# A change to a kernel

A Trainium2 kernel in raw Bass. Each change is traced through the code before it is run; then its result is given, and at the end why.

## The inputs

From the reference program:

~~~python
D_MODEL = 1024
BATCH = 1
SEQ = 2048
DEPTH = 1
CHUNK = 64
EPS = 1e-6
GLA_HEADS = 4
GLA_DK = D_MODEL // 2 // GLA_HEADS
GLA_DV = D_MODEL // GLA_HEADS
GLA_RANK = 16
GLA_TAU = 16.0
SWA_HD = 64
SWA_HEADS = D_MODEL // SWA_HD
SWA_KV_HEADS = max(SWA_HEADS // 8, 1)
WINDOW = 128
WINDOW_CHUNKS = max(WINDOW // CHUNK, 1)
ROPE_THETA = 10000.0
GLA_QK = GLA_HEADS * GLA_DK
GLA_V = GLA_HEADS * GLA_DV
SWA_Q = SWA_HEADS * SWA_HD
SWA_KV = SWA_KV_HEADS * SWA_HD
SPLITS = (GLA_QK, GLA_QK, GLA_V, GLA_RANK, GLA_V, SWA_Q, SWA_KV, SWA_KV, SWA_Q, D_MODEL, D_MODEL)
D_IN = GLA_QK + GLA_QK + GLA_V + GLA_RANK + GLA_V + SWA_Q + SWA_KV + SWA_KV + SWA_Q + D_MODEL + D_MODEL
kernel_name = "hybrid_gla_swa_sink_gated_merge"
_drawn_inputs = setup_inputs
def setup_inputs(seed: int = 0) -> dict:
    key = jax.random.key(seed)
    ks = jax.random.split(key, 16)
    f32 = jnp.float32
    x = jax.random.normal(ks[0], (BATCH, SEQ, D_MODEL), f32)
    offset = jax.random.randint(ks[1], (BATCH, 1), 0, 4096, dtype=jnp.int32)
    positions = (offset + jnp.arange(SEQ, dtype=jnp.int32)[None, :]).astype(jnp.int32)
    g_pre = 1.0 + 0.02 * jax.random.normal(ks[2], (DEPTH, D_MODEL), f32)
    w_in = jax.random.normal(ks[3], (DEPTH, D_MODEL, D_IN), f32) * D_MODEL ** -0.5
    w_decay_up = jax.random.normal(ks[4], (DEPTH, GLA_RANK, GLA_QK), f32) * GLA_RANK ** -0.5
    b_decay_up = 0.1 * jax.random.normal(ks[5], (DEPTH, GLA_QK), f32)
    g_gla = 1.0 + 0.02 * jax.random.normal(ks[6], (DEPTH, GLA_HEADS, GLA_DV), f32)
    attn_sinks = 0.5 * jax.random.normal(ks[7], (DEPTH, SWA_HEADS), f32)
    w_branch_gla = jax.random.normal(ks[8], (DEPTH, GLA_V, D_MODEL), f32) * GLA_V ** -0.5
    w_branch_swa = jax.random.normal(ks[9], (DEPTH, SWA_Q, D_MODEL), f32) * SWA_Q ** -0.5
    b_merge = 0.02 * jax.random.normal(ks[10], (DEPTH, 2 * D_MODEL), f32)
    w_out = jax.random.normal(ks[11], (DEPTH, D_MODEL, D_MODEL), f32) * D_MODEL ** -0.5
    g_post = 1.0 + 0.02 * jax.random.normal(ks[12], (DEPTH, D_MODEL), f32)
    return {"x": x, "positions": positions, "g_pre": g_pre, "w_in": w_in,
            "w_decay_up": w_decay_up, "b_decay_up": b_decay_up, "g_gla": g_gla,
            "attn_sinks": attn_sinks, "w_branch_gla": w_branch_gla, "w_branch_swa": w_branch_swa,
            "b_merge": b_merge, "w_out": w_out, "g_post": g_post}
def setup_inputs(seed=0):
    import zlib
    import numpy as np
    out = dict(_drawn_inputs(seed))
    spreads = {}
    factors = {'g_gla': 3.944, 'attn_sinks': 8.0, 'b_merge': 8.0, 'g_post': 4.081}
    for name, (base, spread) in spreads.items():
        noise = np.random.default_rng([zlib.crc32(name.encode()), seed]).standard_normal(out[name].shape)
        drawn = base * np.exp(spread * noise) if base else spread * noise
        out[name] = __import__('jax').numpy.asarray(drawn.astype(out[name].dtype))
    for name, factor in factors.items():
        out[name] = (out[name] * factor).astype(out[name].dtype)
    return out
~~~

## The kernel

This version passes the check below. Parts that the changes do not touch are left out, as marked.

~~~python
import numpy as np
import concourse.bass as bass
from concourse import mybir
from contextlib import ExitStack
P = 128
D = 1024
SEQ = 2048
TB = 512
NB = SEQ // TB
NT = TB // P
KD = D // P
CW = 256
HEADS_A, DK, DV = 4, 128, 256
CH = 64
HD = 64
GH = 8
RANK = 16
TAU = 16.0
EPS = 1e-6
NEG = -1e30
CHUNKS = ([("lr", 0), ("qA", 0), ("vA", 0), ("kA", 0), ("vA", 1), ("qA", 1), ("vA", 2), ("kA", 1),
           ("vA", 3), ("zA", 0), ("zA", 1), ("zA", 2), ("kvB", 0), ("qB", 0), ("qB", 1), ("zA", 3),
# ... lines 23 to 27 left out
NC = len(CHUNKS)
TOKEN_MAJOR = ("kA", "vA", "kvB", "qB", "out")
UNITS = [(2 * c + j, kind, idx, j) for c, (kind, idx) in enumerate(CHUNKS) for j in range(2)
         if not (kind == "lr" and j)]
NU = len(UNITS)
SLOTS = 2 * NC
UNIT_AT = {u: (kind, idx, j) for u, kind, idx, j in UNITS}
FREED_BY_ACT = [u for u, kind, _, _ in UNITS if kind in ("lr", "qA", "mA", "mB", "out")]
FREED_BY_DVE = [u for u, kind, _, _ in UNITS if kind not in ("lr", "qA", "mA", "mB", "out")]
SCRATCH_USERS = [u for u, kind, _, _ in UNITS if kind in ("kA", "zA", "zB", "kvB", "qB")]
NEWTON = 3
NPB = 3
DVE_HALVES = [(2, 0), (2, 1), (13, 1), (NC + 1, 1)]
POOL_HALVES = [(c, half) for c in range(2, NC + 2) for half in range(2) if (c, half) not in DVE_HALVES]
UNIT_LIST = [u for u, _, _, _ in UNITS]
def unit_no(u):
    return UNIT_LIST.index(u) + 1
def dve_no(u):
    return FREED_BY_DVE.index(u) + 1
def act_no(u):
    return FREED_BY_ACT.index(u) + 1
def scratch_no(u):
    return SCRATCH_USERS.index(u) + 1
def of_kind(*kinds):
    return [u for u, kind, _, _ in UNITS if kind in kinds]
Z_UNITS = of_kind("zA", "zB")
V_UNITS, Q_UNITS, K_UNITS = of_kind("vA"), of_kind("qA"), of_kind("kA")
M_UNITS, YB_UNITS = of_kind("mA", "mB"), of_kind("yB")
ROPE_UNITS = of_kind("kvB", "qB")
OUT_UNITS = of_kind("out")
LOGITS = {3: (0, 1), 5: (2, 3)}
LOGIT_BANK = [0, 3, 4, 0]
SUFFIX = {5: (0, 1), 7: (2, 3)}
SUFFIX_BANK = [1, 3, 1, 3]
UPD = {8 + n: n for n in range(16)}
READ = {9 + n: n for n in range(16)}
OTR = {u: e for e, u in enumerate(of_kind("zA"))}
OTR_BANK = [3, 4, 3, 4, 3, 4, 2, 3]
KTR = 28
QTR = {32 + 3 * s: s for s in range(8)}
SCORE = {33 + 3 * s: s for s in range(8)}
PTR = {35 + 3 * s: s for s in range(8)}
PV = {36 + 3 * s: s for s in range(8)}
Y_SPLIT = {u + 1: (e,) for e, u in enumerate(YB_UNITS[:-1])}
Y_SPLIT[YB_UNITS[-1]] = (KD - 2, KD - 1)
XSTAT = {66 + t: t for t in range(NT)}
XRSTD = 70
XNORM = {71 + t: t for t in range(NT)}
XTR = {76 + g: (2 * g, 2 * g + 1) for g in range(4)}
def two_pi_parts(n):
    rest, parts = 2 * np.pi, []
    for _ in range(n - 1):
        unit = 2.0 ** (np.floor(np.log2(abs(rest))) - 6)
        part = float(np.round(rest / unit) * unit)
        parts.append(part)
        rest -= part
    return parts + [float(np.float32(rest))]
CONST_COLS = dict(ident=128, later=128, chunk_of=2, bias_row=1, one=1,
                  half_pi=1, inv_freq=32)
def const_array():
    c = {k: np.zeros((P, n), np.float32) for k, n in CONST_COLS.items()}
    r = np.arange(P)
    c["ident"][r, r] = 1
    c["later"][:] = (r[:, None] > r[None, :]) & (r[:, None] // CH == r[None, :] // CH)
    c["chunk_of"][r, r // CH] = 1
    c["bias_row"][2 * RANK] = 1
    c["one"][:] = 1
    c["half_pi"][:] = np.pi / 2
    c["inv_freq"][:] = (10000.0 ** (-np.arange(HD // 2) / (HD // 2))).astype(np.float32)
    return np.concatenate(list(c.values()), axis=1)
class Count:
    def __init__(self, sem, per_block, unit=1, done_before=0):
        self.sem, self.per, self.unit, self.done_before = sem, per_block, unit, done_before
    def credit(self, eng):
        if self.per > self.done_before:
            eng.sem_inc(self.sem, (self.per - self.done_before) * self.unit)
    def at(self, i, n):
        return i * (self.per * self.unit) + (self.per + n) * self.unit
def build(nc, x, w, w_decay, pos, cols, sinks, gpost, consts, out):
    f32, f32r, i32 = mybir.dt.float32, mybir.dt.float32r, mybir.dt.int32
    ALU, ACT, AX = mybir.AluOpType, mybir.ActivationFunctionType, mybir.AxisListType
    ds = bass.ds
    with ExitStack() as ctx:
        place = {"at": (nc.sbuf_base + 31) // 32 * 32}
        def region(nbytes):
            at = place["at"]
            place["at"] = at + nbytes
            return at
        def tile(name, shape, dt=f32, at=None):
            nbytes = 4 * int(np.prod(shape[1:]))
            return nc.alloc_sbuf_tensor_at(name, list(shape), dt,
                                           offset=region((nbytes + 31) // 32 * 32) if at is None else at)
# ... lines 120 to 124 left out
        at = region(2 * KD * TB * 4)
        g_hi = tile("g_hi", [P, KD, TB], f32r, at)
        g_lo = tile("g_lo", [P, KD, TB], f32r, at + KD * TB * 4)
        x_res = tile("x_res", [P, NT, D], f32, at)
        K1 = 1024
        at = region(40 * K1)
# ... lines 131 to 139 left out
        at = region(KD * TB * 4)
        oa = tile("oa", [P, NT, D], f32, at)
        y_sum = tile("y_sum", [P, KD, TB], f32, at)
        rows = tile("rows", [P, NT, D], f32, at)
        at = region(16 * K1)
# ... lines 145 to 151 left out
        x_in = tile("x_in", [P, NT, D], f32, at)
        at = region(8 * K1)
# ... lines 154 to 157 left out
        at = region(8 * K1)
        scratch = [[tile(f"scratch{s}{j}", [P, TB], f32, at + (4 * s + 2 * j) * K1) for j in range(2)]
                   for s in range(2)]
        pos_i = tile("pos_i", [P, NB * NT], i32, at + 6 * K1)
        pos_f = tile("pos_f", [P, NB * NT], f32, at + 7 * K1)
# ... lines 163 to 169 left out
        gpost_sb = tile("gpost_sb", [P, D])
        wdecay_sb = tile("wdecay_sb", [64, HEADS_A * DK])
        const_sb = tile("const_sb", [P, sum(CONST_COLS.values())])
        cols_sb = tile("cols_sb", [P, 32])
        half_bm = tile("half_bm", [P, 16])
        quarter_g = tile("quarter_g", [P, 8])
        sink_sb = tile("sink_sb", [P, 16])
# ... lines 177 to 181 left out
        x_stat = tile("row_stat", [P, NT, 2, 6])
        x_sm = tile("row_terms", [P, 10, NT])
# ... lines 184 to 187 left out
        ang, turns = scratch[0]
        r_abs = scratch[1][0]
        cs, col = {}, 0
# ... lines 191 to 193 left out
        pu = [ctx.enter_context(nc.psum_tensor(f"pu{b}", [P, TB], f32)) for b in range(NPB)]
        pm = [ctx.enter_context(nc.psum_tensor(f"pm{b}", [P, TB], f32)) for b in range(5)]
        def count(name, per, unit=1, done_before=0):
            return Count(ctx.enter_context(nc.semaphore(name)), per, unit, done_before)
        def plain(name):
            return ctx.enter_context(nc.semaphore(name))
        const_in = plain("const_in")
        raw_in = [count(f"raw_in{h}", NC, 16, 2) for h in range(2)]
        x_in_ok = count("x_in_ok", NT, 16, NT)
        x_res_ok = count("x_res_ok", NT, 16)
        stored = count("stored", NT, 16, NT)
# ... lines 205 to 231 left out
        y_hi_ok = count("y_hi_ok", KD)
        h_hi_ok = count("h_hi_ok", KD, done_before=KD)
        trig_ok = plain("trig_ok")
        w_lo_dve_ok = count("w_lo_dve_ok", len(DVE_HALVES), done_before=1)
        freed_dve = count("freed_dve", len(FREED_BY_DVE))
        RSTD_LINKS = 4 + 2 + 3 * NEWTON
        ROW_LINKS = 1 + RSTD_LINKS
        dve_seq = count("dve_seq", (3 + HEADS_A) * ROW_LINKS + 2 + 6 * 8 + 4,
                        done_before=ROW_LINKS + 2)
        abs_ok = count("abs_ok", NT)
        log_a_ok = count("log_a_ok", NT)
        state_ok = count("state_ok", 32)
# ... lines 244 to 248 left out
        sink_d_ok = count("sink_d_ok", 8)
        p_norm_ok = count("p_norm_ok", 8)
        pt_odd_ok = count("pt_odd_ok", 8)
        x_norm_ok = count("x_norm_ok", NT, done_before=NT)
        y_sum_ok = count("y_sum_ok", KD)
        o_scaled_ok = count("o_scaled_ok", NT)
        o_dve_ok = count("o_dve_ok", 2)
        h_lo_ok = count("h_lo_ok", KD, done_before=KD)
        prep_ok = plain("prep_ok")
        w_lo_ok = count("w_lo_ok", len(POOL_HALVES), done_before=3)
        scratch_free = count("scratch_free", len(SCRATCH_USERS))
        y_lo_ok = count("y_lo_ok", KD)
        o_pool_ok = count("o_pool_ok", 2)
        zeroed = plain("zeroed")
        ACT_COUNTS = [w_hi_ok, freed_act, act_seq, softplus_ok, decay_ok, v_hi_ok, kd_hi_ok,
                      oa_ok, z_tanh_ok, g_hi_ok, k_odd_ok, q_t_ok, p_exp_ok,
                      pt_even_ok, ob_ok, y_hi_ok, h_hi_ok]
        DVE_COUNTS = [w_lo_dve_ok, freed_dve, dve_seq, abs_ok, log_a_ok, state_ok, oa_norm_ok, gated_ok,
                      k_even_ok, v_even_ok, shift_ok, sink_d_ok, p_norm_ok, pt_odd_ok,
                      x_norm_ok, y_sum_ok, o_scaled_ok, o_dve_ok, h_lo_ok]
        PE_COUNTS = [unit_done, logits_ok, suffix_ok, upd_ok, read_ok, otr_ok, ktr_ok, qtr_ok,
                     score_ok, ptr_ok, pv_ok, xtr_ok]
        POOL_COUNTS = [w_lo_ok, scratch_free, y_lo_ok, o_pool_ok, stored]
        SP_COUNTS = raw_in + [x_in_ok, x_res_ok]
        def w_half_no(c, half):
            return 2 * c + half - 3
        def lo_part(c, half):
            made = (c + NC if c < 2 else c, half)
            halves, owner = (DVE_HALVES, w_lo_dve_ok) if made in DVE_HALVES else (POOL_HALVES, w_lo_ok)
            return owner, halves.index(made) + 1 - (len(halves) if c < 2 else 0)
        def as_f32(ap):
            return ap.bitcast(f32)
        block = ctx.enter_context(nc.Block())
        @block.sync
        def _(sp):
            for c in SP_COUNTS:
                c.credit(sp)
            def load_w(c, half):
                sp.dma_start(w_raw[half][:, :, :], w[c, :, half * (KD // 2):(half + 1) * (KD // 2), :]) \
                  .then_inc(raw_in[half].sem, 16)
            def load_x(dst, at, c):
                for t in range(NT):
                    sp.dma_start(dst[:, t, :], x[ds(at + t * P, P), :]).then_inc(c.sem, 16)
            load_x(x_in, 0, x_in_ok)
            for dst, src in ((const_sb, consts), (cols_sb, cols)):
                sp.dma_start(dst[:, :], src).then_inc(const_in, 16)
            for half in range(2):
                load_w(0, half)
            for half in range(2):
                own, n = lo_part(NC, half)
                sp.wait_ge(own.sem, own.at(-1, n))
                load_w(1, half)
            with sp.Fori(0, NB) as i:
                for c in range(2, NC + 2):
                    for half in range(2):
                        own, n = lo_part(c - 1, half)
                        sp.wait_ge(own.sem, own.at(i, n))
                        load_w(c % NC, half)
                    if c == 32:
                        sp.wait_ge(pv_ok.sem, pv_ok.at(i, 8))
                        load_x(x_in, ((i + 1) % NB) * TB, x_in_ok)
                    if c == 39:
                        sp.wait_ge(unit_done.sem, unit_done.at(i, unit_no(75)))
                        load_x(x_res, i * TB, x_res_ok)
            for c in raw_in + [x_in_ok, x_res_ok, stored]:
                sp.wait_ge(c.sem, c.at(NB - 1, c.per))
        @block.tensor
        def _(pe):
# ... lines 317 to 319 left out
            def passes(a_hi, a_lo, b_hi, b_lo):
                return ((a_hi, b_hi), (a_hi, b_lo), (a_lo, b_hi))
            def x_transpose(i, k):
                if k >= 4:
                    pe.wait_ge(h_lo_ok.sem, h_lo_ok.at(i, k - 3))
                for t in range(NT):
                    last = tr(pm[k % 4][:, t * P:(t + 1) * P], x_in[:, t, k * P:(k + 1) * P], cs["ident"])
                last.then_inc(xtr_ok.sem, 1)
            def unit(i, u):
# ... lines 329 to 340 left out
                own, c_free = ((FREED_BY_ACT, freed_act) if prev in FREED_BY_ACT
                               else (FREED_BY_DVE, freed_dve))
                pe.wait_ge(c_free.sem, c_free.at(i, own.index(prev) + 1 - (len(own) if back else 0)))
                if kind in ("yA", "yB"):
                    if idx == 0 and j == 0:
# ... lines 346 to 373 left out
            def logits(i, t):
                pe.wait_ge(freed_act.sem, freed_act.at(i, 1))
                if t == 3:
                    pe.wait_ge(log_a_ok.sem, log_a_ok.at(i, 1))
                mm(pm[LOGIT_BANK[t]][:, :], lr_t[0:64, t * P:(t + 1) * P], wdecay_sb[:, :],
                   start=True, stop=True).then_inc(logits_ok.sem, 1)
            def suffix(i, t):
                pe.wait_ge(log_a_ok.sem, log_a_ok.at(i, t + 1))
                if t >= 2:
                    pe.wait_ge(decay_ok.sem, decay_ok.at(i, t - 1))
                g = log_a[t % 2]
                mm(pm[SUFFIX_BANK[t]][:, :], cs["later"], g[:, :], start=True, stop=True)
                for h in range(HEADS_A):
                    o = (t * HEADS_A + h) * 2
                    last = mm(pm[2][:, o:o + 2], g[:, h * DK:(h + 1) * DK], cs["chunk_of"],
                              start=True, stop=True)
                last.then_inc(suffix_ok.sem, 1)
# ... lines 391 to 405 left out
            def read_state(i, n):
                h, t = divmod(n, NT)
                pe.wait_ge(state_ok.sem, state_ok.at(i, 2 * n + 2))
                if t == 0:
                    pe.wait_ge(freed_act.sem, freed_act.at(i, act_no(Q_UNITS[h])))
                if n:
                    pe.wait_ge(oa_ok.sem, oa_ok.at(i, n))
                for c, s in enumerate((s_mid[:, :], state[:, h, :])):
                    tok = slice(t * P + c * CH, t * P + (c + 1) * CH)
                    last = mm(pm[2][c * CH:(c + 1) * CH, 0:DV], q_a[h // 2][:, h % 2, tok], s,
                              start=True, stop=True)
                last.then_inc(read_ok.sem, 1)
            def o_transpose(i, e):
                pe.wait_ge(oa_norm_ok.sem, oa_norm_ok.at(i, NT * (e // 2 + 1)))
                if e == 6:
                    pe.wait_ge(oa_ok.sem, oa_ok.at(i, 16))
                elif e >= 2:
                    pe.wait_ge(gated_ok.sem, gated_ok.at(i, e - 1))
                for t in range(NT):
                    last = tr(pm[OTR_BANK[e]][:, t * P:(t + 1) * P], oa[:, t, e * P:(e + 1) * P],
                              cs["ident"])
                last.then_inc(otr_ok.sem, 1)
            def k_transpose(i):
                pe.wait_ge(scratch_free.sem, scratch_free.at(i, scratch_no(25)))
                pe.wait_ge(state_ok.sem, state_ok.at(i, 32))
                for g in range(2):
                    for t in range(NT):
                        last = tr(pm[g][:, t * P:(t + 1) * P],
                                  k_rope[:, t, g, :, :].rearrange("p a b -> p (a b)"), cs["ident"])
                    last.then_inc(ktr_ok.sem, 1)
            def q_transpose(i, s):
                g, t = divmod(s, NT)
                if t == 0:
                    pe.wait_ge(scratch_free.sem, scratch_free.at(i, scratch_no(29 + 6 * g)))
                if s == 0:
                    pe.wait_ge(gated_ok.sem, gated_ok.at(i, 6))
                else:
                    pe.wait_ge(q_t_ok.sem, q_t_ok.at(i, s))
                for e in range(4):
                    last = tr(pm[4][:, e * P:(e + 1) * P],
                              q_rope[:, t, (4 * g + e) * P:(4 * g + e + 1) * P], cs["ident"])
                last.then_inc(qtr_ok.sem, 1)
            def scores_wait(i, s):
                pe.wait_ge(q_t_ok.sem, q_t_ok.at(i, s + 1))
                if s == 0:
                    pe.wait_ge(k_even_ok.sem, k_even_ok.at(i, 3))
                    pe.wait_ge(k_odd_ok.sem, k_odd_ok.at(i, 2))
                    pe.wait_ge(gated_ok.sem, gated_ok.at(i, 7))
                    mm(pm[1][:, 0:2], cs["ident"], cs["chunk_of"], start=True, stop=True)
                else:
                    pe.wait_ge(pt_even_ok.sem, pt_even_ok.at(i, s))
                    pe.wait_ge(pt_odd_ok.sem, pt_odd_ok.at(i, s))
            def scores(i, s):
                g, t = divmod(s, NT)
                q = q_t[s % 2]
                for par in range(2):
                    dims = slice(par * HD, (par + 1) * HD)
                    for c, keys in enumerate((k_even, k_odd)):
                        rows_ = slice(c * CH, (c + 1) * CH)
                        for e in range(4):
                            last = mm(pm[1 + par][rows_, e * P:(e + 1) * P],
                                      q[dims, e, rows_], keys[dims, g, t, :],
                                      start=True, stop=True)
                last.then_inc(score_ok.sem, 1)
            def p_transpose(i, s):
                pe.wait_ge(p_norm_ok.sem, p_norm_ok.at(i, s + 1))
                for hh in range(GH):
                    last = tr(pm[1 + hh // 4][:, (hh % 4) * P:(hh % 4 + 1) * P],
                              prob[s % 2][:, hh, :], cs["ident"])
                last.then_inc(ptr_ok.sem, 1)
# ... lines 476 to 488 left out
                                  prob_t[:, par * 4:(par + 1) * 4, c * CH:(c + 1) * CH],
                                  start=True, stop=True)
                last.then_inc(pv_ok.sem, 1)
            pe.wait_ge(const_in, 32)
            pe.wait_ge(x_norm_ok.sem, x_norm_ok.at(-1, NT))
            for k in range(KD):
                x_transpose(-1, k)
            pe.wait_ge(zeroed, 4)
            pe.wait_ge(stored.sem, stored.at(-1, NT))
            with pe.Fori(0, NB) as i:
                for u in range(SLOTS):
# ... lines 500 to 523 left out
                    if u in XTR:
                        if XTR[u][0] == 0:
                            pe.wait_ge(x_norm_ok.sem, x_norm_ok.at(i, NT))
                            pe.wait_ge(ob_ok.sem, ob_ok.at(i, 8))
                        for k in XTR[u]:
# ... lines 529 to 532 left out
        def _(act):
            for c in ACT_COUNTS:
                c.credit(act)
            A = nc.scalar.activation
            seq = {"n": 0}
            def link(i, ins):
                seq["n"] += 1
                ins.then_inc(act_seq.sem, 1)
                act.wait_ge(act_seq.sem, act_seq.at(i, seq["n"]))
            def split_w(i, c, half):
                act.wait_ge(raw_in[half].sem, raw_in[half].at(i, c - 1))
                act.wait_ge(unit_done.sem, unit_done.at(i, unit_no(2 * c - 3) if c > 2 else c - 1))
                ks = slice(half * (KD // 2), (half + 1) * (KD // 2))
                A(w_hi[c % 2][:, ks, :], w_raw[half][:, :, :], ACT.Copy).then_inc(w_hi_ok.sem, 1)
            def x_split(i, k):
                act.wait_ge(xtr_ok.sem, xtr_ok.at(i, k + 1))
                A(h_hi[:, k, :], pm[k % 4][:, :], ACT.Copy, scale=cols_sb[:, k:k + 1]) \
                    .then_inc(h_hi_ok.sem, 1)
            for c in (NC, NC + 1):
                for half in range(2):
                    split_w(-1, c, half)
            act.wait_ge(const_in, 32)
            for k in range(KD):
                x_split(-1, k)
            act.wait_ge(prep_ok, ROPE_PREP)
            A(sin[:, :, :].rearrange("p a b -> p (a b)"), ang[:, :], ACT.Sin).then_inc(trig_ok, 1)
            A(cos[:, :, :].rearrange("p a b -> p (a b)"), r_abs[:, :], ACT.Sin, scale=-1.0,
              bias=cs["half_pi"]).then_inc(trig_ok, 1)
            with act.Fori(0, NB) as i:
                seq["n"] = 0
                for u in range(SLOTS):
# ... lines 564 to 581 left out
                    if u in READ:
                        h, t = divmod(READ[u], NT)
                        act.wait_ge(read_ok.sem, read_ok.at(i, READ[u] + 1))
                        if READ[u] == 0:
                            act.wait_ge(stored.sem, stored.at(i, 0))
                        A(oa[:, t, h * DV:(h + 1) * DV], pm[2][:, 0:DV], ACT.Copy).then_inc(oa_ok.sem, 1)
                    if u == KTR:
                        for g in range(2):
# ... lines 590 to 650 left out
                    elif kind == "kA":
# ... lines 652 to 654 left out
                        A(kd_hi[:, 2 * j:2 * j + 2, :].rearrange("p a b -> p (a b)"), pair[0][:, :],
                          ACT.Copy).then_inc(kd_hi_ok.sem, 1)
                    elif kind in ("zA", "zB"):
                        act.wait_ge(scratch_free.sem, scratch_free.at(i, scratch_no(u) - 2))
                        A(pair[0][:, :], bank[:, :], ACT.Tanh, scale=0.5).then_inc(z_tanh_ok.sem, 1)
                    elif kind in ("mA", "mB"):
                        m = M_UNITS.index(u)
# ... lines 662 to 675 left out
        def _(dve):
            for c in DVE_COUNTS:
                c.credit(dve)
            V = nc.vector
            seq = {"n": 0}
            def link(i, ins):
                seq["n"] += 1
                ins.then_inc(dve_seq.sem, 1)
                dve.wait_ge(dve_seq.sem, dve_seq.at(i, seq["n"]))
            def split_w(i, c, half):
                if (c, half) not in DVE_HALVES:
                    return
                dve.wait_ge(w_hi_ok.sem, w_hi_ok.at(i, w_half_no(c, half)))
                ks = slice(half * (KD // 2), (half + 1) * (KD // 2))
                V.tensor_tensor(w_lo[c % 2][:, ks, :], w_raw[half][:, :, :], as_f32(w_hi[c % 2][:, ks, :]),
                                ALU.subtract).then_inc(w_lo_dve_ok.sem, 1)
            def row_stats(i, stat, src, t, half):
                ins = V.bn_stats(stat[:, t, half, :], src[:, t, half * 512:(half + 1) * 512])
                if t == NT - 1 and half:
                    link(i, ins)
            def row_mean(i, stat, sm, width):
                tiles = stat.shape[1]
                v = stat[:, :, :, :].rearrange("p t h (e c) -> p (t h e) c", c=3)
                flat = sm[:, :, :].rearrange("p a b -> p (a b)")
                n = v.shape[1]
                link(i, V.tensor_tensor(flat[:, 0:n], v[:, :, 1], v[:, :, 1], ALU.mult))
                link(i, V.scalar_tensor_tensor(flat[:, n:2 * n], flat[:, 0:n], float(width * tiles // n),
                                               v[:, :, 2], ALU.mult, ALU.add))
                link(i, V.reduce_sum(sm[:, 8, :], flat[:, n:2 * n].rearrange("p (t e) -> p t e", t=tiles),
                                     AX.X))
                link(i, V.tensor_scalar(sm[:, 9, :], sm[:, 8, :], 1.0 / width, EPS, ALU.mult, ALU.add))
            def row_rstd(i, sm):
                bits = sm[:, :, :].bitcast(i32)
                link(i, V.tensor_scalar(bits[:, 0, :], bits[:, 9, :], 1, None, ALU.arith_shift_right))
                link(i, V.tensor_scalar(bits[:, 5, :], bits[:, 0, :], -1, 0x5F3759DF, ALU.mult, ALU.add))
                for _ in range(NEWTON):
                    link(i, V.scalar_tensor_tensor(sm[:, 2, :], sm[:, 5, :], -0.5, sm[:, 9, :],
                                                   ALU.mult, ALU.mult))
                    link(i, V.tensor_tensor(sm[:, 3, :], sm[:, 2, :], sm[:, 5, :], ALU.mult))
                    link(i, V.scalar_tensor_tensor(sm[:, 5, :], sm[:, 3, :], 1.5, sm[:, 5, :],
                                                   ALU.add, ALU.mult))
            def x_norm(i, t):
                V.tensor_scalar(x_in[:, t, :], x_in[:, t, :], x_sm[:, 5, t:t + 1], None, ALU.mult) \
                    .then_inc(x_norm_ok.sem, 1)
            def x_split(i, k):
                dve.wait_ge(h_hi_ok.sem, h_hi_ok.at(i, k + 1))
                V.scalar_tensor_tensor(h_lo[:, k, :], pm[k % 4][:, :], cols_sb[:, k:k + 1],
                                       as_f32(h_hi[:, k, :]), ALU.mult, ALU.subtract) \
                    .then_inc(h_lo_ok.sem, 1)
            seq["n"] = dve_seq.per - dve_seq.done_before
            dve.wait_ge(const_in, 32)
            dve.wait_ge(x_in_ok.sem, x_in_ok.at(-1, NT))
            for t in range(NT):
                for half in range(2):
                    row_stats(-1, x_stat, x_in, t, half)
            row_mean(-1, x_stat, x_sm, D)
            row_rstd(-1, x_sm)
            for t in range(NT):
                x_norm(-1, t)
            split_w(-1, NC + 1, 1)
            for k in range(KD):
                x_split(-1, k)
            link(-1, V.tensor_scalar(quarter_g[:, :], cols_sb[:, 8:16], 0.25, None, ALU.mult))
            seq["n"] += 1
            assert seq["n"] == dve_seq.per, seq
            V.tensor_scalar(half_bm[:, :], cols_sb[:, 16:32], 0.5, None, ALU.mult) \
                .then_inc(dve_seq.sem, 1)
            prep = {"n": 0}
            dve.wait_ge(stored.sem, stored.at(-1, NT))
            def step(ins):
                prep["n"] += 1
                ins.then_inc(prep_ok, 1)
                dve.wait_ge(prep_ok, prep["n"])
            a3 = ang[:, :].rearrange("p (t f) -> p t f", t=NB * NT)
            step(V.tensor_copy(pos_f[:, :], pos_i[:, :]))
            step(V.tensor_tensor(a3, pos_f[:, :].unsqueeze(2).broadcast_to([P, NB * NT, HD // 2]),
                                 cs["inv_freq"].unsqueeze(1).broadcast_to([P, NB * NT, HD // 2]), ALU.mult))
            magic = float(1.5 * 2 ** 23)
            for scale, parts in ((4096.0, 6), (1.0, 6)):
                step(V.tensor_scalar(turns[:, :], ang[:, :], float(1 / (2 * np.pi * scale)), magic,
                                     ALU.mult, ALU.add))
                step(V.tensor_scalar(turns[:, :], turns[:, :], -magic, scale, ALU.add, ALU.mult))
                for part in two_pi_parts(parts):
                    step(V.scalar_tensor_tensor(ang[:, :], turns[:, :], -part, ang[:, :],
                                                ALU.mult, ALU.add))
            step(V.tensor_scalar(ang[:, :], ang[:, :], 3.1415925, -3.1415925, ALU.min, ALU.max))
            step(V.scalar_tensor_tensor(r_abs[:, :], ang[:, :], -1.0, ang[:, :], ALU.mult, ALU.max))
            assert prep["n"] == ROPE_PREP
            dve.wait_ge(trig_ok, 2)
            dve.wait_ge(zeroed, 4)
            def rope(i, u):
                kind, idx, j = UNIT_AT[u]
                heads = 2 if kind == "kvB" else CW // HD
                r_cos, r_sin = scratch[SCRATCH_USERS.index(u) % 2]
                for a in range(2):
                    o = pu[u % NPB][:, a * CW:a * CW + heads * HD].rearrange("p (h e) -> p h e", e=HD // 2)
                    oh = pu[u % NPB][:, a * CW:a * CW + heads * HD] \
                        .rearrange("p (h x e) -> p h x e", x=2, e=HD // 2)
                    dst = slice(a * CW, a * CW + heads * HD)
                    table = ds(i * NT + (2 * j + a), 1)
                    V.tensor_tensor(r_cos[:, dst].rearrange("p (h e) -> p h e", e=HD // 2), o,
                                    cos[:, table, :].broadcast_to([P, 2 * heads, HD // 2]), ALU.mult)
                    d = r_sin[:, dst].rearrange("p (h x e) -> p h x e", x=2, e=HD // 2)
                    for x_ in range(2):
                        last = V.tensor_tensor(d[:, :, x_, :], oh[:, :, 1 - x_, :],
                                               sin[:, table, :].broadcast_to([P, heads, HD // 2]), ALU.mult)
                return last
            with dve.Fori(0, NB) as i:
                seq["n"] = 0
                for u in range(SLOTS):
                    if u >= 2:
                        split_w(i, u // 2 + 1, u % 2)
                    if u == SLOTS - 1:
                        split_w(i, NC + 1, 1)
                    if u in LOGITS:
                        for t in LOGITS[u]:
                            logit = pm[LOGIT_BANK[t]]
                            dve.wait_ge(logits_ok.sem, logits_ok.at(i, t + 1))
# ... lines 794 to 805 left out
                    if u in UPD:
# ... lines 807 to 812 left out
                        V.scalar_tensor_tensor(s_mid[:, :], state[:, h, :], decay_s[:, t, h, 0:1],
                                               pm[0][:, 0:DV], ALU.mult, ALU.add).then_inc(state_ok.sem, 1)
                        dve.wait_ge(state_ok.sem, state_ok.at(i, 2 * n + 1))
                        V.scalar_tensor_tensor(state[:, h, :], s_mid[:, :], decay_s[:, t, h, 1:2],
                                               pm[1][:, 0:DV], ALU.mult, ALU.add).then_inc(state_ok.sem, 1)
                    if u - 1 in READ:
                        h, t = divmod(READ[u - 1], NT)
# ... lines 820 to 928 left out
                    elif kind in ("zA", "zB"):
                        dve.wait_ge(z_tanh_ok.sem, z_tanh_ok.at(i, Z_UNITS.index(u) + 1))
                        V.scalar_tensor_tensor(pair[0][:, :], pair[0][:, :], 1.0, bank[:, :],
                                               ALU.add, ALU.mult).then_inc(free, 1)
                    elif kind == "yA":
                        e = 2 * idx + j
                        dve.wait_ge(freed_act.sem, freed_act.at(i, act_no(u - 2)))
                        dve.wait_ge(unit_done.sem, unit_done.at(i, unit_no(u)))
                        V.scalar_tensor_tensor(y_sum[:, e, :], gate[e % 4][:, :], 1.0, bank[:, :],
                                               ALU.add, ALU.mult).then_inc(free, 1)
                    elif kind == "yB":
                        e = 2 * idx + j
# ... lines 941 to 943 left out
                        V.scalar_tensor_tensor(gt[:, :], gt[:, :], 1.0, bank[:, :],
                                               ALU.add, ALU.mult).then_inc(free, 1)
                        dve.wait_ge(freed_dve.sem, freed_dve.at(i, dve_no(u)))
                        V.tensor_tensor(y_sum[:, e, :], y_sum[:, e, :], gt[:, :], ALU.add) \
# ... lines 948 to 963 left out
                    elif kind == "out":
# ... lines 965 to 969 left out
                        if idx == 3:
# ... lines 971 to 973 left out
                            for t in range(2):
                                r = rows[:, 2 * j + t, :]
                                V.scalar_tensor_tensor(r, r, o_sm[j][:, 5, t:t + 1], gpost_sb[:, :],
                                                       ALU.mult, ALU.mult).then_inc(o_scaled_ok.sem, 1)
                            dve.wait_ge(x_res_ok.sem, x_res_ok.at(i, NT))
                            dve.wait_ge(o_scaled_ok.sem, o_scaled_ok.at(i, 2 * j + 2))
                            V.tensor_tensor(r, r, x_res[:, 2 * j + 1, :], ALU.add).then_inc(o_dve_ok.sem, 1)
            assert seq["n"] == dve_seq.per, seq
        @block.gpsimd
        def _(pool):
            for c in POOL_COUNTS:
                c.credit(pool)
            G = nc.gpsimd
            TT = G.tensor_tensor
            def split_w(i, c, half):
                if (c, half) in DVE_HALVES:
                    return
                pool.wait_ge(w_hi_ok.sem, w_hi_ok.at(i, w_half_no(c, half)))
                ks = slice(half * (KD // 2), (half + 1) * (KD // 2))
                if c == NC:
                    own = slice(RANK, 2 * RANK)
                    TT(w_hi[0][:, ks, own], w_raw[half][:, :, own], as_f32(w_hi[0][:, ks, own]),
                       ALU.subtract).then_inc(w_lo_ok.sem, 1)
                else:
                    TT(w_lo[c % 2][:, ks, :], w_raw[half][:, :, :], as_f32(w_hi[c % 2][:, ks, :]),
                       ALU.subtract).then_inc(w_lo_ok.sem, 1)
            def add_rows(i, j):
                pool.wait_ge(x_res_ok.sem, x_res_ok.at(i, NT))
                pool.wait_ge(o_scaled_ok.sem, o_scaled_ok.at(i, 2 * j + 1))
                TT(rows[:, 2 * j, :], rows[:, 2 * j, :], x_res[:, 2 * j, :], ALU.add) \
                    .then_inc(o_pool_ok.sem, 1)
            def store_rows(i, j):
                pool.wait_ge(o_pool_ok.sem, o_pool_ok.at(i, j + 1))
                pool.wait_ge(o_dve_ok.sem, o_dve_ok.at(i, j + 1))
                for t in (2 * j, 2 * j + 1):
                    pool.dma_start(out[ds(i * TB + t * P, P), :], rows[:, t, :]).then_inc(stored.sem, 16)
            for dst, src in ((wdecay_sb, w_decay), (pos_i, pos), (sink_sb, sinks), (gpost_sb, gpost)):
                pool.dma_start(dst[:, :], src).then_inc(stored.sem, 16)
            G.memset(state[:, :, :], 0.0).then_inc(zeroed, 1)
            G.memset(k_odd[:, :, :, :], 0.0).then_inc(zeroed, 1)
            G.memset(v_odd[:, :, :], 0.0).then_inc(zeroed, 1)
# ... lines 1015 to 1018 left out
            with pool.Fori(0, NB) as i:
                for u in range(SLOTS):
                    if u >= 2:
                        split_w(i, u // 2 + 1, u % 2)
                    if u - 1 in Z_UNITS:
                        _, idx, j = UNIT_AT[u - 1]
                        e = 2 * idx + j
                        pool.wait_ge(g_hi_ok.sem, g_hi_ok.at(i, Z_UNITS.index(u - 1) + 1))
                        TT(g_lo[:, e, :], scratch[SCRATCH_USERS.index(u - 1) % 2][0][:, :],
                           as_f32(g_hi[:, e, :]), ALU.subtract).then_inc(scratch_free.sem, 1)
                    for e in Y_SPLIT.get(u, ()):
                        pool.wait_ge(y_hi_ok.sem, y_hi_ok.at(i, e + 1))
                        TT(y_lo[:, e, :], y_sum[:, e, :], as_f32(y_hi[:, e, :]), ALU.subtract) \
                            .then_inc(y_lo_ok.sem, 1)
# ... lines 1033 to 1038 left out
                    if kind == "kA":
                        pool.wait_ge(kd_hi_ok.sem, kd_hi_ok.at(i, K_UNITS.index(u) + 1))
                        rows_ = slice(2 * j, 2 * j + 2)
                        TT(kd_lo[:, rows_, :].rearrange("p a b -> p (a b)"), pair[0][:, :],
                           as_f32(kd_hi[:, rows_, :].rearrange("p a b -> p (a b)")), ALU.subtract) \
                            .then_inc(done, 1)
                    elif kind in ("kvB", "qB"):
                        pool.wait_ge(freed_dve.sem, freed_dve.at(i, dve_no(u)))
                        r_cos, r_sin = pair
                        if kind == "qB":
# ... lines 1049 to 1071 left out
ROPE_PREP = 2 + 2 * (2 + 6) + 2
INS = ["x", "w", "w_decay", "pos", "cols", "sinks", "gpost", "consts"]
def kernel(x, positions, g_pre, w_in, w_decay_up, b_decay_up, g_gla, attn_sinks,
# ... lines 1075 to 1081 left out
        src, col = {"yA": (wa, 0), "yB": (wb, 0), "out": (wo, 0)}.get(kind, (w_in, first.get(kind)))
        width = RANK if kind == "lr" else CW
        part = src[:, col + idx * CW:col + idx * CW + width]
        part = part.reshape(KD, P, width).transpose(1, 0, 2)
# ... lines 1086 to 1088 left out
    w_decay = np.zeros((64, HEADS_A * DK), np.float32)
    w_decay[:2 * RANK] = np.tile(np.asarray(w_decay_up)[0], (2, 1))
    w_decay[2 * RANK] = np.asarray(b_decay_up)[0]
    cols = np.concatenate([np.asarray(a)[0].reshape(-1, P).T for a in (g_pre, g_gla, b_merge)], axis=1)
    sinks = np.asarray(attn_sinks)[0].reshape(2, 4, 2).transpose(0, 2, 1).reshape(1, 16)
# ... lines 1094 to 1101 left out
    args = [nc.dram_tensor(f"in_{n}", arrays[n].shape, mybir.dt.from_np(arrays[n].dtype),
                           kind="ExternalInput").ap() for n in INS]
    out = nc.dram_tensor("out_y", (SEQ, D), mybir.dt.float32, kind="ExternalOutput").ap()
# ... lines 1105 to 1108 left out
~~~

## The check

Each version is built for the chip and then run in the instruction-level simulator with its race detector on. The run must end, and the outputs must be finite and agree with the reference within bounds. A version can fail by a data race, a semaphore race, a deadlock, NaN or inf, wrong values, a read of memory that it has not written, or a refusal by the build. The simulator fills memory that was never written with NaN and refuses most reads of bytes that still belong to an earlier tile.

## Change 1, to the kernel above

~~~diff
--- before.py
+++ after.py
@@ -232,12 +232,14 @@
         y_hi_ok = count("y_hi_ok", KD)
         h_hi_ok = count("h_hi_ok", KD, done_before=KD)
         trig_ok = plain("trig_ok")
+        x_square_ok = plain("x_square_ok")
+        x_norm_act_ok = plain("x_norm_act_ok")
         w_lo_dve_ok = count("w_lo_dve_ok", len(DVE_HALVES), done_before=1)
         freed_dve = count("freed_dve", len(FREED_BY_DVE))
         RSTD_LINKS = 4 + 2 + 3 * NEWTON
         ROW_LINKS = 1 + RSTD_LINKS
         dve_seq = count("dve_seq", (3 + HEADS_A) * ROW_LINKS + 2 + 6 * 8 + 4,
-                        done_before=ROW_LINKS + 2)
+                        done_before=RSTD_LINKS - 4 + 2)
         abs_ok = count("abs_ok", NT)
         log_a_ok = count("log_a_ok", NT)
         state_ok = count("state_ok", 32)
@@ -249,12 +251,13 @@
         sink_d_ok = count("sink_d_ok", 8)
         p_norm_ok = count("p_norm_ok", 8)
         pt_odd_ok = count("pt_odd_ok", 8)
-        x_norm_ok = count("x_norm_ok", NT, done_before=NT)
+        x_norm_ok = count("x_norm_ok", NT, done_before=2)
         y_sum_ok = count("y_sum_ok", KD)
         o_scaled_ok = count("o_scaled_ok", NT)
         o_dve_ok = count("o_dve_ok", 2)
         h_lo_ok = count("h_lo_ok", KD, done_before=KD)
         prep_ok = plain("prep_ok")
+        x_rstd_ok = plain("x_rstd_ok")
         w_lo_ok = count("w_lo_ok", len(POOL_HALVES), done_before=3)
         scratch_free = count("scratch_free", len(SCRATCH_USERS))
         y_lo_ok = count("y_lo_ok", KD)
@@ -289,9 +292,9 @@
             def load_x(dst, at, c):
                 for t in range(NT):
                     sp.dma_start(dst[:, t, :], x[ds(at + t * P, P), :]).then_inc(c.sem, 16)
+            for dst, src in ((const_sb, consts), (cols_sb, cols), (pos_i, pos)):
+                sp.dma_start(dst[:, :], src).then_inc(const_in, 16)
             load_x(x_in, 0, x_in_ok)
-            for dst, src in ((const_sb, consts), (cols_sb, cols)):
-                sp.dma_start(dst[:, :], src).then_inc(const_in, 16)
             for half in range(2):
                 load_w(0, half)
             for half in range(2):
@@ -489,8 +492,9 @@
                                   prob_t[:, par * 4:(par + 1) * 4, c * CH:(c + 1) * CH],
                                   start=True, stop=True)
                 last.then_inc(pv_ok.sem, 1)
-            pe.wait_ge(const_in, 32)
+            pe.wait_ge(const_in, 48)
             pe.wait_ge(x_norm_ok.sem, x_norm_ok.at(-1, NT))
+            pe.wait_ge(x_norm_act_ok, 2)
             for k in range(KD):
                 x_transpose(-1, k)
             pe.wait_ge(zeroed, 4)
@@ -548,10 +552,19 @@
                 act.wait_ge(xtr_ok.sem, xtr_ok.at(i, k + 1))
                 A(h_hi[:, k, :], pm[k % 4][:, :], ACT.Copy, scale=cols_sb[:, k:k + 1]) \
                     .then_inc(h_hi_ok.sem, 1)
-            for c in (NC, NC + 1):
-                for half in range(2):
-                    split_w(-1, c, half)
-            act.wait_ge(const_in, 32)
+            act.wait_ge(x_in_ok.sem, x_in_ok.at(-1, NT))
+            for t in range(NT):
+                A(rows[:, t, :], x_in[:, t, :], ACT.Square, accum_out=x_sm[:, 8, t:t + 1]) \
+                    .then_inc(x_square_ok, 1)
+            for half in range(2):
+                split_w(-1, NC, half)
+            act.wait_ge(x_rstd_ok, 1)
+            for t in (2, 3):
+                A(x_in[:, t, :], x_in[:, t, :], ACT.Copy, scale=x_sm[:, 5, t:t + 1]) \
+                    .then_inc(x_norm_act_ok, 1)
+            for half in range(2):
+                split_w(-1, NC + 1, half)
+            act.wait_ge(const_in, 48)
             for k in range(KD):
                 x_split(-1, k)
             act.wait_ge(prep_ok, ROPE_PREP)
@@ -704,16 +717,25 @@
                 link(i, V.reduce_sum(sm[:, 8, :], flat[:, n:2 * n].rearrange("p (t e) -> p t e", t=tiles),
                                      AX.X))
                 link(i, V.tensor_scalar(sm[:, 9, :], sm[:, 8, :], 1.0 / width, EPS, ALU.mult, ALU.add))
-            def row_rstd(i, sm):
+            def row_rstd(i, sm, done=None):
                 bits = sm[:, :, :].bitcast(i32)
                 link(i, V.tensor_scalar(bits[:, 0, :], bits[:, 9, :], 1, None, ALU.arith_shift_right))
                 link(i, V.tensor_scalar(bits[:, 5, :], bits[:, 0, :], -1, 0x5F3759DF, ALU.mult, ALU.add))
-                for _ in range(NEWTON):
+                for step in range(NEWTON):
                     link(i, V.scalar_tensor_tensor(sm[:, 2, :], sm[:, 5, :], -0.5, sm[:, 9, :],
                                                    ALU.mult, ALU.mult))
                     link(i, V.tensor_tensor(sm[:, 3, :], sm[:, 2, :], sm[:, 5, :], ALU.mult))
-                    link(i, V.scalar_tensor_tensor(sm[:, 5, :], sm[:, 3, :], 1.5, sm[:, 5, :],
-                                                   ALU.add, ALU.mult))
+                    ins = V.scalar_tensor_tensor(sm[:, 5, :], sm[:, 3, :], 1.5, sm[:, 5, :],
+                                                 ALU.add, ALU.mult)
+                    if done is not None and step == NEWTON - 1:
+                        ins.then_inc(done, 1)
+                    else:
+                        link(i, ins)
+            def add_rows(i, j):
+                dve.wait_ge(x_res_ok.sem, x_res_ok.at(i, NT))
+                dve.wait_ge(o_scaled_ok.sem, o_scaled_ok.at(i, 2 * j + 2))
+                r = rows[:, 2 * j + 1, :]
+                V.tensor_tensor(r, r, x_res[:, 2 * j + 1, :], ALU.add).then_inc(o_dve_ok.sem, 1)
             def x_norm(i, t):
                 V.tensor_scalar(x_in[:, t, :], x_in[:, t, :], x_sm[:, 5, t:t + 1], None, ALU.mult) \
                     .then_inc(x_norm_ok.sem, 1)
@@ -722,45 +744,51 @@
                 V.scalar_tensor_tensor(h_lo[:, k, :], pm[k % 4][:, :], cols_sb[:, k:k + 1],
                                        as_f32(h_hi[:, k, :]), ALU.mult, ALU.subtract) \
                     .then_inc(h_lo_ok.sem, 1)
+            a3 = ang[:, :].rearrange("p (t f) -> p t f", t=NB * NT)
+            magic = float(1.5 * 2 ** 23)
+            prep = {"n": 0}
+            def step(ins):
+                prep["n"] += 1
+                ins.then_inc(prep_ok, 1)
+                dve.wait_ge(prep_ok, prep["n"])
+            def whole_turns(scale):
+                step(V.tensor_scalar(turns[:, :], ang[:, :], float(1 / (2 * np.pi * scale)), magic,
+                                     ALU.mult, ALU.add))
+                step(V.tensor_scalar(turns[:, :], turns[:, :], -magic, scale, ALU.add, ALU.mult))
+            def take_turns(parts):
+                for part in parts:
+                    step(V.scalar_tensor_tensor(ang[:, :], turns[:, :], -part, ang[:, :],
+                                                ALU.mult, ALU.add))
+            parts = two_pi_parts(6)
             seq["n"] = dve_seq.per - dve_seq.done_before
-            dve.wait_ge(const_in, 32)
-            dve.wait_ge(x_in_ok.sem, x_in_ok.at(-1, NT))
-            for t in range(NT):
-                for half in range(2):
-                    row_stats(-1, x_stat, x_in, t, half)
-            row_mean(-1, x_stat, x_sm, D)
-            row_rstd(-1, x_sm)
-            for t in range(NT):
+            dve.wait_ge(const_in, 48)
+            step(V.tensor_copy(pos_f[:, :], pos_i[:, :]))
+            step(V.tensor_tensor(a3, pos_f[:, :].unsqueeze(2).broadcast_to([P, NB * NT, HD // 2]),
+                                 cs["inv_freq"].unsqueeze(1).broadcast_to([P, NB * NT, HD // 2]), ALU.mult))
+            whole_turns(4096.0)
+            take_turns(parts)
+            whole_turns(1.0)
+            take_turns(parts[0:1])
+            dve.wait_ge(x_square_ok, NT)
+            link(-1, V.tensor_scalar(x_sm[:, 9, :], x_sm[:, 8, :], 1.0 / D, EPS, ALU.mult, ALU.add))
+            row_rstd(-1, x_sm, x_rstd_ok)
+            dve.wait_ge(x_rstd_ok, 1)
+            for t in range(2):
                 x_norm(-1, t)
+            take_turns(parts[1:3])
             split_w(-1, NC + 1, 1)
             for k in range(KD):
                 x_split(-1, k)
+            take_turns(parts[3:6])
+            step(V.tensor_scalar(ang[:, :], ang[:, :], 3.1415925, -3.1415925, ALU.min, ALU.max))
+            step(V.scalar_tensor_tensor(r_abs[:, :], ang[:, :], -1.0, ang[:, :], ALU.mult, ALU.max))
+            assert prep["n"] == ROPE_PREP
             link(-1, V.tensor_scalar(quarter_g[:, :], cols_sb[:, 8:16], 0.25, None, ALU.mult))
             seq["n"] += 1
             assert seq["n"] == dve_seq.per, seq
             V.tensor_scalar(half_bm[:, :], cols_sb[:, 16:32], 0.5, None, ALU.mult) \
                 .then_inc(dve_seq.sem, 1)
-            prep = {"n": 0}
             dve.wait_ge(stored.sem, stored.at(-1, NT))
-            def step(ins):
-                prep["n"] += 1
-                ins.then_inc(prep_ok, 1)
-                dve.wait_ge(prep_ok, prep["n"])
-            a3 = ang[:, :].rearrange("p (t f) -> p t f", t=NB * NT)
-            step(V.tensor_copy(pos_f[:, :], pos_i[:, :]))
-            step(V.tensor_tensor(a3, pos_f[:, :].unsqueeze(2).broadcast_to([P, NB * NT, HD // 2]),
-                                 cs["inv_freq"].unsqueeze(1).broadcast_to([P, NB * NT, HD // 2]), ALU.mult))
-            magic = float(1.5 * 2 ** 23)
-            for scale, parts in ((4096.0, 6), (1.0, 6)):
-                step(V.tensor_scalar(turns[:, :], ang[:, :], float(1 / (2 * np.pi * scale)), magic,
-                                     ALU.mult, ALU.add))
-                step(V.tensor_scalar(turns[:, :], turns[:, :], -magic, scale, ALU.add, ALU.mult))
-                for part in two_pi_parts(parts):
-                    step(V.scalar_tensor_tensor(ang[:, :], turns[:, :], -part, ang[:, :],
-                                                ALU.mult, ALU.add))
-            step(V.tensor_scalar(ang[:, :], ang[:, :], 3.1415925, -3.1415925, ALU.min, ALU.max))
-            step(V.scalar_tensor_tensor(r_abs[:, :], ang[:, :], -1.0, ang[:, :], ALU.mult, ALU.max))
-            assert prep["n"] == ROPE_PREP
             dve.wait_ge(trig_ok, 2)
             dve.wait_ge(zeroed, 4)
             def rope(i, u):
@@ -787,6 +815,7 @@
                         split_w(i, u // 2 + 1, u % 2)
                     if u == SLOTS - 1:
                         split_w(i, NC + 1, 1)
+                        add_rows(i, 0)
                     if u in LOGITS:
                         for t in LOGITS[u]:
                             logit = pm[LOGIT_BANK[t]]
@@ -975,9 +1004,8 @@
                                 r = rows[:, 2 * j + t, :]
                                 V.scalar_tensor_tensor(r, r, o_sm[j][:, 5, t:t + 1], gpost_sb[:, :],
                                                        ALU.mult, ALU.mult).then_inc(o_scaled_ok.sem, 1)
-                            dve.wait_ge(x_res_ok.sem, x_res_ok.at(i, NT))
-                            dve.wait_ge(o_scaled_ok.sem, o_scaled_ok.at(i, 2 * j + 2))
-                            V.tensor_tensor(r, r, x_res[:, 2 * j + 1, :], ALU.add).then_inc(o_dve_ok.sem, 1)
+                            if j == 1:
+                                add_rows(i, j)
             assert seq["n"] == dve_seq.per, seq
         @block.gpsimd
         def _(pool):
@@ -1007,8 +1035,10 @@
                 pool.wait_ge(o_dve_ok.sem, o_dve_ok.at(i, j + 1))
                 for t in (2 * j, 2 * j + 1):
                     pool.dma_start(out[ds(i * TB + t * P, P), :], rows[:, t, :]).then_inc(stored.sem, 16)
-            for dst, src in ((wdecay_sb, w_decay), (pos_i, pos), (sink_sb, sinks), (gpost_sb, gpost)):
-                pool.dma_start(dst[:, :], src).then_inc(stored.sem, 16)
+            for dst, src in ((wdecay_sb[:, :], w_decay), (sink_sb[:, :], sinks),
+                             (gpost_sb[:, 0:D // 2], gpost[:, 0:D // 2]),
+                             (gpost_sb[:, D // 2:D], gpost[:, D // 2:D])):
+                pool.dma_start(dst, src).then_inc(stored.sem, 16)
             G.memset(state[:, :, :], 0.0).then_inc(zeroed, 1)
             G.memset(k_odd[:, :, :, :], 0.0).then_inc(zeroed, 1)
             G.memset(v_odd[:, :, :], 0.0).then_inc(zeroed, 1)
~~~

### Trace

**Step 1. The hunks.**
- Counts: new `x_square_ok`, `x_norm_act_ok`, `x_rstd_ok`. The `done_before` of `dve_seq` becomes `RSTD_LINKS - 4 + 2`, that of `x_norm_ok` becomes 2.
- SP: `const_in` now covers consts, cols and pos (48), issued before x.
- PE: waits `const_in` 48 and `x_norm_act_ok` 2.
- ACT: `Square` of x into `rows` with `accum_out=x_sm[:, 8, t]`, and normalises tiles 2 and 3. Chunk NC+1 is split later.
- DVE: `row_rstd` gets `done`; `add_rows` becomes a function; rope preparation is interleaved with the x prologue; bn_stats leaves the prologue; `add_rows(i, 0)` moves to slot SLOTS-1.
- Pool: pos leaves the prologue DMAs, gpost comes in two halves.

**Step 2. dve_seq.** RSTD_LINKS = 4+2+9 = 15, so done_before = 13. Prologue increments: mean 1, `row_rstd` 2+9-1 = 10, `quarter_g` 1, `half_bm` 1, total 13. `seq["n"]` starts at per-13 and reaches per at the assert. Loop calls pass no `done` and still make 11 links each. The DVE tail adds no link. Counts agree.

**Step 3. x_norm_ok.** Credit 4-2 = 2, plus two DVE increments = 4. PE waits `at(-1, 4)` = -4+8 = 4. The ACT tiles are covered by `pe.wait_ge(x_norm_act_ok, 2)`. Both engines' writes to `x_in` therefore precede the transposes.

**Step 4. Rope preparation count.** ROPE_PREP = 2+2*8+2 = 20. New order: 2, `whole_turns` 2, parts 6, `whole_turns` 2, parts 1+2+3, clamp and abs 2, total 20. Slices 0:1, 1:3, 3:6 cover six parts once, and `turns` is not rewritten between them. Each step waits for its own increment. The loop variable `step` in `row_rstd` is local to that function, so the closure `step` survives.

**Step 5. pos.** Who writes `pos_i` before `tensor_copy(pos_f, pos_i)`? SP's third DMA. DVE waits `const_in` 48, the full count of three DMAs. The Trainium skill, "DMA: Bandwidth & Descriptors", states that only the full increment proves landing; 48 is reachable only when all three are complete. `pos_i` at 6K, `pos_f` at 7K, `ang` 0-2K, `turns` 2-4K, `r_abs` 4-6K do not overlap.

**Step 6. stored.** per 4, done_before 4, credit 0. Pool issues wdecay, sink and two gpost halves: 64. Waits on `stored.at(-1, NT)` = 64 hold. The gpost halves, columns 0:512 and 512:1024, cover the tile.

**Step 7. Square.** ACT waits `x_in_ok.at(-1, 4)` = 64 = four loads. Output goes to `rows`, 16 KiB, sharing bytes with `oa` and `y_sum`; no printed prologue instruction uses them. The first loop writer is ACT's `oa` copy. Is that ordered after Square? DVE waits `x_square_ok` 4, later increments `prep_ok`, and ACT waits `prep_ok` 20 before the loop. Ordered. Both operands are SBUF fp32 and the accumulator output is one fp32 column, which the skill's ScalarE page lists as a feature of ACTIVATE.

**Step 8. x_sm.** DVE reads columns `[:, 8, :]` after `x_square_ok` 4, so all four sums exist. It writes row 9 with a link; `row_rstd` reads only 9, 0, 5, 2, 3, each written first. The last Newton result increments `x_rstd_ok`; ACT and DVE both wait for it before reading row 5 as a scalar. This satisfies the skill's VectorE warning that a `[P,1]` scalar needs a semaphore even on the same engine. bn_stats is gone, yet sum of squares / D + EPS is the same mean of squares.

**Step 9. Removed `x_in_ok` wait on DVE.** `x_norm` rewrites `x_in` tiles 0 and 1. DVE is behind `x_square_ok`, which follows ACT's `x_in_ok` wait and ACT's reads. ACT's in-place write of tiles 2 and 3 also comes after `x_rstd_ok`, so its own Squares are complete. The later loop write of `x_sm` row 5 follows ACT's read through `x_norm_act_ok`, PE, `xtr_ok`, `h_hi_ok`.

**Step 10. Prologue deadlock.** ACT: Squares, split NC (raw count 41), wait rstd, norm, split NC+1 (42). SP loads chunk 1 after Pool's lo halves of NC, which need only ACT's split NC, placed before the rstd wait. DVE needs consts and Squares to give rstd; its `split_w(-1, NC + 1, 1)` comes after. No cycle. The `w_hi_ok` order (42,0), (42,1), (43,0), (43,1) is kept. PSUM banks in `x_split` keep PE → ACT → DVE through `xtr_ok`, `h_hi_ok`, `h_lo_ok`.

**Step 11. The moved addition.** Taking 42 chunks from the kinds in SPLITS plus yA, yB and out, SLOTS = 84. If the last out chunk is last in order, slot 82 scales rows 0 and 1 (`o_scaled_ok` 2); slot 83 runs `add_rows(i, 0)`, waiting for `at(i, 2)`, then slot 83's own body adds row 3. Increments of `o_dve_ok` remain two per block, in order.

**Step 12. Can Pool's store block it?** `add_rows(i, 0)` now stands behind `split_w(i, 43, 1)`, which needs `w_hi_ok` 84, then raw data that SP loads after Pool's half (42,1), done by Pool at the top of slot 83. If Pool called `store_rows(i, 0)` in slot 82, its wait for `o_dve_ok.at(i, 1)` would close a cycle. That call is in left-out lines. Printed lines only show `add_rows` and `store_rows` as separate functions and the half (42,1) at the top of slot 83; a call anywhere from slot 83 on, after that split, has no such cycle. This stays open.

**Step 13. x_res and rows at the wrap.** The later read of `x_res[:, 1, :]` still precedes `o_dve_ok`, which precedes the store. ACT waits `stored.at(i, 0)` at READ 0, slot 9, before `oa` is written; the first zA unit, whose gate goes to `g_hi`, comes later. Closed.

**Step 14. Weighing.** Counts, prologue orderings and operands all close. The riskiest new access is ACT's in-place scaling of `x_in[:, 2:4]`, closed by `act.wait_ge(x_rstd_ok, 1)` and `pe.wait_ge(x_norm_act_ok, 2)`. The remaining doubt is the hidden place of Pool's first store, a possible deadlock that no printed line establishes. The forecast is a pass.

Verdict before the run: it passes the check (chance of passing: 83 in 100).

### Result

The version passed the check.

## Why change 1 passed

A near version failed with a semaphore race:

~~~text
SemaphoreRace: Activation (I-4672) waits for semaphore $103 x_in_ok >= 16, which can be met by SP (I-138) (incremented it to 16) and also by SP (I-141) (incremented it to 64): on hardware the wait may pass after either.
~~~

From that version to this one (the hunks that bear on the fault; 2 others are left out):

~~~diff
--- before.py
+++ after.py
@@ -553,6 +553,6 @@
                 A(h_hi[:, k, :], pm[k % 4][:, :], ACT.Copy, scale=cols_sb[:, k:k + 1]) \
                     .then_inc(h_hi_ok.sem, 1)
+            act.wait_ge(x_in_ok.sem, x_in_ok.at(-1, NT))
             for t in range(NT):
-                act.wait_ge(x_in_ok.sem, x_in_ok.at(-1, t + 1))
                 A(rows[:, t, :], x_in[:, t, :], ACT.Square, accum_out=x_sm[:, 8, t:t + 1]) \
                     .then_inc(x_square_ok, 1)
~~~

The place most easily broken is ACT's first read of `x_in`. `load_x` issues four DMAs that all increment `x_in_ok`, 16 each, with no wait between them. `x_in_ok` has `done_before=NT`, so its credit is 0 and `x_in_ok.at(-1, NT)` is 64, the sum of all four. The single `act.wait_ge(x_in_ok.sem, x_in_ok.at(-1, NT))` before the Square loop therefore passes only when every tile has landed.

The near version waited inside the loop with `x_in_ok.at(-1, t + 1)`. Its first threshold was 16, and the message says `x_in_ok >= 16` can be met by SP (I-138) or by SP (I-141), which brought it to 64. The deciding rule stands in the message and in the Trainium skill's DMA page: with several DMAs in flight on one semaphore, a partial count does not say which one landed. Engine completions of later tiles can fill the 16 while tile 0 is incomplete. The kernel before the change was protected by the same full count, on DVE: `dve.wait_ge(x_in_ok.sem, x_in_ok.at(-1, NT))`. Here DVE inherits the order through `x_square_ok`, which counts ACT's four Squares.

On a chip. No chip run of this version is shown, and a pass in the simulator leaves that open.

The trace in hindsight. The forecast was right. Step 7 decided it by quoting the wait for 64 as four loads; step 5 had stated the full-count rule, though for `const_in`. Neither step named the partial thresholds of `x_in_ok` as the danger, and step 14 ranked ACT's in-place scaling as riskier. Recounted: 13 `dve_seq` increments in the prologue, 20 preparation steps, `stored` at 64, 84 slots. Step 12 rested on left-out lines, the place of Pool's first `store_rows`; step 11 assumed that the last out chunk comes last. The run ended, so the cycle feared in step 12 does not occur in this program.

To carry over. When a prologue read moves to another engine and its wait is split per tile, check whether the tile DMAs share one semaphore while in flight; if they do, no wait on that semaphore for less than their full sum proves that any tile has landed.
